# A change to a kernel

A Trainium2 kernel in raw Bass for eight cores. Each change is traced through the code before it is run; then its result is given, and at the end why.

## The inputs

From the reference program:

~~~python
D_MODEL = 1024
BATCH = 8
SEQ = 4096
DEPTH = 2
PLE_DIM = 256
N_MIXERS = 2
N_GLA_LAYERS = (DEPTH + 1) // 2
N_SWA_LAYERS = DEPTH // 2
GLA_HEADS = 4
GLA_DK = D_MODEL // 2 // GLA_HEADS
GLA_DV = D_MODEL // GLA_HEADS
GLA_LOWRANK = 16
GLA_TAU = 16.0
GLA_CHUNK = 64
GLA_IN_COLS = 2 * GLA_HEADS * GLA_DK + 2 * GLA_HEADS * GLA_DV + GLA_LOWRANK
SWA_HEAD_DIM = 64
SWA_Q_HEADS = D_MODEL // SWA_HEAD_DIM
SWA_KV_HEADS = 4
SWA_WINDOW = 128
SWA_BLOCK = 128
SWA_IN_COLS = (SWA_Q_HEADS + 2 * SWA_KV_HEADS) * SWA_HEAD_DIM
D_FF = 4 * D_MODEL
DEEPNORM_ALPHA = (2.0 * DEPTH) ** 0.25
DEEPNORM_BETA = (8.0 * DEPTH) ** -0.25
LN_EPS = 1e-5
RMS_EPS = 1e-5
kernel_name = 'hybrid_gla_swa_sink_deepnorm'
def setup_inputs(seed: int = 0) -> dict:
    key = jax.random.key(seed)
    ks = jax.random.split(key, 22)
    nrm = jax.random.normal
    f32 = jnp.float32
    D = D_MODEL
    x = nrm(ks[0], (BATCH, SEQ, D), f32)
    p = nrm(ks[1], (DEPTH, BATCH, SEQ, PLE_DIM), f32)
    gla_w_in = nrm(ks[2], (N_GLA_LAYERS, D, GLA_IN_COLS), f32) * D ** -0.5
    gla_w_gk_up = nrm(ks[3], (N_GLA_LAYERS, GLA_LOWRANK, GLA_HEADS * GLA_DK), f32) * GLA_LOWRANK ** -0.5
    gla_b_gk = 0.1 * nrm(ks[4], (N_GLA_LAYERS, GLA_HEADS * GLA_DK), f32)
    gla_norm_g = 1.0 + 0.02 * nrm(ks[5], (N_GLA_LAYERS, GLA_DV), f32)
    gla_w_out = nrm(ks[6], (N_GLA_LAYERS, GLA_HEADS * GLA_DV, D), f32) * (GLA_HEADS * GLA_DV) ** -0.5 * DEEPNORM_BETA
    swa_w_qkv = nrm(ks[7], (N_SWA_LAYERS, D, SWA_IN_COLS), f32) * D ** -0.5
    swa_b_qkv = 0.02 * nrm(ks[8], (N_SWA_LAYERS, SWA_IN_COLS), f32)
    swa_sinks = 0.5 * nrm(ks[9], (N_SWA_LAYERS, SWA_Q_HEADS), f32)
    swa_w_out = nrm(ks[10], (N_SWA_LAYERS, SWA_Q_HEADS * SWA_HEAD_DIM, D), f32) * (SWA_Q_HEADS * SWA_HEAD_DIM) ** -0.5 * DEEPNORM_BETA
    swa_b_out = 0.02 * nrm(ks[11], (N_SWA_LAYERS, D), f32)
    mlp_w_up = nrm(ks[12], (DEPTH, D, D_FF), f32) * D ** -0.5
    mlp_w_down = nrm(ks[13], (DEPTH, D_FF, D), f32) * D_FF ** -0.5 * DEEPNORM_BETA
    ln1_g = 1.0 + 0.02 * nrm(ks[14], (DEPTH, D), f32)
    ln1_b = 0.02 * nrm(ks[15], (DEPTH, D), f32)
    ln2_g = 1.0 + 0.02 * nrm(ks[16], (DEPTH, D), f32)
    ln2_b = 0.02 * nrm(ks[17], (DEPTH, D), f32)
    ple_w_proj = nrm(ks[18], (DEPTH, PLE_DIM, D), f32) * PLE_DIM ** -0.5
    ple_w_gate = nrm(ks[19], (DEPTH, D, D), f32) * D ** -0.5
    ple_b_gate = 0.02 * nrm(ks[20], (DEPTH, D), f32)
    return {'x': x, 'p': p,
            'gla_w_in': gla_w_in, 'gla_w_gk_up': gla_w_gk_up, 'gla_b_gk': gla_b_gk,
            'gla_norm_g': gla_norm_g, 'gla_w_out': gla_w_out,
            'swa_w_qkv': swa_w_qkv, 'swa_b_qkv': swa_b_qkv, 'swa_sinks': swa_sinks,
            'swa_w_out': swa_w_out, 'swa_b_out': swa_b_out,
            'mlp_w_up': mlp_w_up, 'mlp_w_down': mlp_w_down,
            'ln1_g': ln1_g, 'ln1_b': ln1_b, 'ln2_g': ln2_g, 'ln2_b': ln2_b,
            'ple_w_proj': ple_w_proj, 'ple_w_gate': ple_w_gate, 'ple_b_gate': ple_b_gate}
~~~

## The kernel

This version passes the check below. Parts that the changes do not touch are left out, as marked.

~~~python
from contextlib import ExitStack
import numpy as np
import concourse.bass as bass
import concourse.mybir as mybir
from concourse.bass_utils import run_bass_kernel_spmd
F32 = mybir.dt.float32
BF16 = mybir.dt.bfloat16
AF = mybir.ActivationFunctionType
ALU = mybir.AluOpType
D = 1024
SEQ = 4096
NB = 8
G = 512
NT = G // 128
NG = SEQ // G
NJ = 2 * NG
UW = 4096
ALPHA = float((2.0 * 2) ** 0.25)
LN_EPS = 1e-5
RMS_EPS = 1e-5
GLA_TAU = 16.0
HALF_LN = -0.6931471805599453
QSCALE = float(128 ** -0.5)
SLOTS = 7
def _fm(W):
    K, M = W.shape
    kc, mc = K // 128, M // 128
    return np.ascontiguousarray(W.reshape(kc, 128, mc, 128).transpose(1, 2, 0, 3)).reshape(128, mc * kc * 128)
def _tm(W, width):
    K, M = W.shape
    kc, nh = K // 128, M // width
    return np.ascontiguousarray(W.reshape(kc, 128, nh, width).transpose(1, 2, 0, 3)).reshape(128, nh * kc * width)
def _hperm():
    cols = []
    for c in range(2):
        for j in range(4):
            for hd in (8 * c + j, 8 * c + 4 + j):
                cols.extend(range(hd * 64, hd * 64 + 64))
    return np.array(cols)
# ... lines 40 to 43 left out
UNITS = (L0_UNITS, L1_UNITS)
NU = L0_N + L1_N
SM_BGK, SM_BQ, SM_BK, SM_SNK, SM_ROW, SM_LNC = 0, 4, 12, 14, 22, 278
SM_W = SM_LNC + 64
# ... lines 48 to 90 left out
def prep_core(x, p):
    T = x.shape[0]
    ng = T // G
    xt = np.ascontiguousarray(x.reshape(ng, G, 8, 128).transpose(0, 3, 2, 1)).reshape(ng, 128, 8 * G)
    pt = np.ascontiguousarray(p.reshape(2, ng, G, 2, 128).transpose(0, 1, 4, 3, 2)).reshape(2, ng, 128, 2 * G)
    return dict(x=np.ascontiguousarray(x), xt=xt, pt=pt)
def layer_of(j):
    return j // NG
def group_of(j):
    return j % NG
def on_act(kind, *key):
    if kind == "up":
        return key[1] % 4 != 3
    if kind == "tr":
        return key[2] % 2 == 1
    if kind == "nrm":
        return key[2] % 2 == 0
    if kind in ("v", "hp"):
        return key[1] % 2 == 0
    return key[1] % 2 == 1
SHARED_UP = 4
HALVED = ("up", "tr", "nrm", "v", "hp", "hc", "ot")
def up_steps(j, m0, m1):
    return [[("up", j, m)] for m in range(m0, m1)]
def down_steps(j):
    out = [[("dn", j, half, uu, t)] for half in range(2) for uu in range(4) for t in range(NT)]
    for t in range(1, NT):
        out[-NT + t].append(("rst", j, 2, t - 1))
    out[-2].append(("nrm", j, 2, 0))
    out[-1].append(("nrm", j, 2, 1))
    return out
def post_steps(j):
    out = [(("rst", j, 2, 3), 0), (("nrm", j, 2, 2), 0), (("nrm", j, 2, 3), 0)]
    for q in range(4):
        out.append((("tr", j, 2, q), 0.5 if q else 4.0))
        out.append((("res", j, 2, q), 0))
    hand = layer_of(j) == 0
    for i in range(2 * NT):
        out.append((("gt", j, i // 2, i % 2), 0.8 if i else 2.0))
        if i:
            out.append((("gb", j, (i - 1) // 2, (i - 1) % 2), 0))
        if hand and i and i % 2 == 0:
            out.append((("hc", j, i // 2 - 1), 0))
        if hand and i > 3 and i % 2 == 0:
            out.append((("hp", j, i // 2 - 2), 0.2))
    out.append((("gb", j, NT - 1, 1), 1.0))
    if j + 1 < NJ:
        out.append((("lp", j + 1), 0))
    if hand:
        out += [(("hc", j, NT - 1), 0), (("hp", j, NT - 2), 0.3), (("hp", j, NT - 1), 2.0)]
    return out
def tail_steps(j, last_half):
    out = last_half
    out += [(("res", j, 1, 0), 0), (("nrm", j, 1, 3), 0), (("res", j, 1, 1), 0)]
    out += [(("tr", j, 1, q), 0.5 if q else 3.0) for q in range(4)]
    out += [(("res", j, 1, 2), 0), (("res", j, 1, 3), 0)]
    return out
def wo_steps(j, t):
    out = [(("wo", j, t, 0), 0.7), (("wo", j, t, 1), 0.7)]
    if t:
        out.insert(1, (("nrm", j, 1, t - 1), 0))
    out.append((("rst", j, 1, t), 0))
    return out
def dense0_steps(j):
    out = [(("gkl", j), 0.6), (("da", j, 0), 0.6), (("da", j, 1), 0)]
    out += [(("v", j, 0, 0), 0.6), (("db", j, 0), 0), (("db", j, 1), 0), (("v", j, 1, 0), 0.6), (("dc", j, 0), 0), (("dc", j, 1), 0)]
    out += [(("v", j, t, 0), 0.6) for t in (2, 3)]
    out += [((k, j, hd), 0.6) for hd in (0, 1) for k in ("q", "k")]
    out += [(("da", j, 2), 0), (("da", j, 3), 0)]
    out += [(("v", j, 0, 1), 0.6), (("db", j, 2), 0), (("db", j, 3), 0), (("v", j, 1, 1), 0.6), (("dc", j, 2), 0), (("dc", j, 3), 0)]
    out += [(("v", j, t, 1), 0.6) for t in (2, 3)]
    out += [((k, j, hd), 0.6) for hd in (2, 3) for k in ("q", "k")]
    out.append((("lh", j), 0))
    late = []
    for half in range(2):
        for t in range(NT):
            out += [(("ra", j, t, half), 0.6)] + late
            late = [(("rb", j, t, half), 0)]
    return out + late
def scan0_steps(j):
    out = [(("kh", j, 0), 0.8), (("ab", j, 0), 0.8), (("kh", j, 1), 0.6), (("ab", j, 1), 0.8)]
    for t in range(NT):
        out += [(("c1", j, t), 1.0), (("c2", j, t), 0), (("sb", j, t), 0)]
        if t:
            proj = wo_steps(j, t - 1)
            out += [(proj[0][0], 1.0)] + proj[1:-2] + [(("og", j, t), 0), (proj[-2][0], 0.3), proj[-1]]
        else:
            out += [(("og", j, t), 0)]
        if t + 2 < NT:
            out += [(("ab", j, t + 2), 1.0), (("kh", j, t + 2), 0.4)]
        out.append((("ot", j, t), 1.2 if t else 2.2))
    last = wo_steps(j, NT - 1)
    last[0] = (last[0][0], 1.5)
    return tail_steps(j, out + last)
def pre1_steps(j):
    out = [(("lh", j), 0)]
    out += [(("q1", j, cc), 1.0) for cc in range(8)]
    out += [(("k1", j, m), 1.0) for m in range(2)]
    out += [(("v1", j, t), 0.8) for t in range(NT)]
    out += [(("bo", j, t), 0) for t in range(NT)]
    nu = 2 * NT
    for u in range(nu + 1):
        if u < nu:
            out.append((("sc", j, u, 0), 1.0))
        if u:
            out += [(("va", j, u - 1), 1.0), (("vb", j, u - 1), 0)]
        if u > 2:
            t, half = (u - 3) // 2, (u - 3) % 2
            out.append((("wo", j, t, half), 0.2))
            if half:
                out.append((("rst", j, 1, t), 0))
            elif t:
                out.append((("nrm", j, 1, t - 1), 0))
        if u:
            out.append((("vc", j, u - 1), 0))
        if u < nu:
            out.append((("sc", j, u, 1), 1.0))
    out.append((("kv", j), 0))
    last = wo_steps(j, NT - 1)
    last[0] = (last[0][0], 1.5)
    return tail_steps(j, out + last)
def woven(main, side, ahead):
    total = sum(gap for _, gap in side)
    rate = (len(main) - ahead) / total if total else 0
    out, at, due = [], 0, 0.0
    for step, gap in side:
        due += gap * rate
        while at < int(due + 1e-6):
            out += main[at]
            at += 1
        out.append(step)
    for m in main[at:]:
        out += m
    return out
def pre_steps(j):
    if layer_of(j):
        return pre1_steps(j)
    dense = dense0_steps(j)
    if j == 2:
        dense = [(step, gap / 4) for step, gap in dense]
    return dense + scan0_steps(j)
def by_group(side):
    out = []
    for step, gap in side:
        if gap or not out:
            out.append([])
        out[-1].append(step)
    return out
def first_jobs():
    out = [("lx", 0), ("lx", 1)] + [s for s, _ in dense0_steps(0)]
    out.insert(out.index(("v", 0, 2, 1)), ("lp", 0))
    out += woven(by_group(dense0_steps(1)), scan0_steps(0), 2)
    out += woven(up_steps(0, 0, 16), scan0_steps(1), 1)
    for k in range(SHARED_UP):
        for group in up_steps(1, 4 * k, 4 * k + 4) + (up_steps(0, 16 + 4 * k, 20 + 4 * k) if k < 4 else []):
            out += group
    for group in down_steps(0):
        out += group
    return out
def whole_order():
    out = first_jobs()
    casts = 0
    for j in range(1, NJ):
        side = [(("lx", j + 1), 0)] + post_steps(j - 1)
        if j + 1 < NJ:
            side += pre_steps(j + 1)
        else:
            side = side[1:]
        main = up_steps(j, 4 * SHARED_UP if j == 1 else 0, 32) + down_steps(j)
        if 2 <= j < 7:
            for at in (4, 16, 28, 40, 52):
                if casts < L1_N:
                    main[at].append(("bg", casts))
                    casts += 1
        out += woven(main, side, 3)
    assert casts == L1_N
    return out + [s for s, _ in post_steps(NJ - 1)]
def unit_of(step):
    kind, j = step[0], step[1] if len(step) > 1 else None
    if j == 1 and (kind in ("v", "q", "k", "ra", "wo") or kind == "up" and step[2] < 4 * SHARED_UP):
        j = 0
    if kind == "up":
        return j, f"up{step[2] // 4}"
    if kind == "dn":
        return j, f"dn{step[2] * 4 + step[3]}"
    if kind == "gt":
        return j, f"gt{step[3]}"
    if kind == "v":
        return j, f"v{step[3]}"
    if kind in ("q", "k"):
        return j, f"{kind}0"
    if kind == "ra":
        return j, f"r{step[3]}"
    if kind == "wo":
        return j, f"wo{step[3]}"
    if kind == "q1":
        return j, f"q{step[2] // 4}"
    if kind in ("k1", "v1"):
        return j, "kv0"
    return None
def block_id(unit):
    j, name = unit
    return UNITS[layer_of(j)][name.rstrip("0123456789")] + int(name.lstrip("abcdefghijklmnopqrstuvwxyz")) + (L0_N if layer_of(j) else 0)
def ring_plan(order):
    first, last = {}, {}
    for i, step in enumerate(order):
        u = unit_of(step)
        if u is not None:
            first.setdefault(u, i)
            last[u] = i
    place, behind = {}, {}
    free = [(-1, s) for s in range(SLOTS)]
    for u in sorted(first, key=first.get):
        at, slot = min(free)
        free.remove((at, slot))
        place[u] = slot
        behind.setdefault(at, []).append(u)
        free.append((last[u], slot))
    return place, behind, first
class Reached:
    def __init__(self):
        self.value = {}
    def __call__(self, name, n):
        if n <= self.value.get(name, 0):
            return False
        self.value[name] = n
        return True
PE_SEMS = ["up", "dn", "tr", "gt", "pj", "hp", "gkl", "da", "v", "q", "k", "ra", "ab", "kh", "c1", "c2", "ot", "wo", "q1", "k1", "v1", "sc", "va"]
DVE_SEMS = ["ini", "up", "dn", "bst", "mv", "nmr", "nrm", "tr", "gt", "pj", "gb", "hc", "hp", "gkl", "db", "v", "q", "k", "rb", "ab", "sf", "og", "ot",
            "wo", "q1", "v1", "sc", "vd", "vc", "car"]
ACT_SEMS = ["ini", "relu", "up", "lnv", "rst", "nrm", "tr", "res", "gt", "hc", "hp", "da1", "da", "dx", "db", "v", "ra", "kh", "ssq", "lns", "c1", "sb", "ot", "k1", "sc", "vl", "vb"]
POOL_SEMS = ["ini", "rm", "res", "dc", "rb", "bo", "sc", "kv"]
def build_nc():
    order = whole_order()
    place, behind, first = ring_plan(order)
    kept = {}
    for i, step in enumerate(order):
        if step[0] in ("v", "q", "k", "ra") and step[1] == 1:
            kept.setdefault(unit_of(step), i)
    store_at = {}
    for u, i in first.items():
        store_at.setdefault(kept.get(u, i), []).append(u)
    seen, fresh = set(), set()
    for u in sorted(first, key=first.get):
        if layer_of(u[0]) == 0 and block_id(u) not in seen:
            seen.add(block_id(u))
            fresh.add(u)
# ... lines 338 to 348 left out
    def stores_before(u):
        return stored[u]
    number, count = {}, {}
    for step in order:
        names = [step]
        if step[0] in HALVED:
# ... lines 355 to 358 left out
    def N(kind, *key):
        return number.get((kind,) + key, 0)
    def evicted(kind, *key):
        if on_act(kind, *key):
            return "act_" + kind, N(kind + "A", *key)
        return "dve_" + kind, N(kind + "D", *key)
    dn_number = {}
    for step in order:
        if step[0] == "dn" and step[3] == 3:
            dn_number[step[1], step[2], step[4]] = len(dn_number) + 1
    def dn_count(j, half, t):
        return dn_number[j, half, t]
    ups = [step for step in order if step[0] == "up"]
    lnr_uses = []
    for step in order:
# ... lines 374 to 379 left out
    x_d = nc.dram_tensor("x", [SEQ, D], F32, kind="ExternalInput").ap()
    xt_d = nc.dram_tensor("xt", [NG, 128, 8 * G], F32, kind="ExternalInput").ap()
    pt_d = nc.dram_tensor("pt", [2, NG, 128, 2 * G], F32, kind="ExternalInput").ap()
    ws_d = nc.dram_tensor("ws", [NU, 128, UW], F32, kind="ExternalInput").ap()
    wpj_d = nc.dram_tensor("wpj", [2, 128, 2048], F32, kind="ExternalInput").ap()
    lnr_d = nc.dram_tensor("lnr", [4, 128, 2 * D], F32, kind="ExternalInput").ap()
    bor_d = nc.dram_tensor("bor", [128, D], F32, kind="ExternalInput").ap()
    wgl_d = nc.dram_tensor("wgl", [128, 256], F32, kind="ExternalInput").ap()
    wgu_d = nc.dram_tensor("wgu", [128, 512], F32, kind="ExternalInput").ap()
    sm_d = nc.dram_tensor("small", [128, SM_W + 256], F32, kind="ExternalInput").ap()
    bgr_d = nc.dram_tensor("bgr", [128, 2 * D], F32, kind="ExternalInput").ap()
    y_d = nc.dram_tensor("y", [SEQ, D], F32, kind="ExternalOutput").ap()
    wsb_d = nc.dram_tensor("wsb", [NU, 128, UW], BF16).ap()
    h1_d = nc.dram_tensor("hmid", [SEQ, D], F32).ap()
    xt1_d = nc.dram_tensor("xtmid", [NG, 128, 8 * G], BF16).ap()
    bos_d = nc.dram_tensor("bos", [128, D], F32).ap()
    st = ExitStack()
    with st:
        def sb(name, shape, dt):
            return st.enter_context(nc.sbuf_tensor(name, shape, dt))
        h_tok = [sb(f"h{c}", [128, NT, D], F32) for c in range(2)]
        xT = [sb(f"xT{c}", [128, 8, G], BF16) for c in range(2)]
        NAR = 32
# ... lines 403 to 420 left out
        mask2 = sb("mask2", [128, 2, 128], BF16)
# ... lines 422 to 433 left out
        ps = [st.enter_context(nc.psum_tensor(f"ps{i}", [128, 512], F32)) for i in range(8)]
        psb = [p_[:].bitcast(BF16) for p_ in ps]
        S = {}
        for e, kinds in (("pe", PE_SEMS), ("dve", DVE_SEMS), ("act", ACT_SEMS), ("pool", POOL_SEMS)):
            for k in kinds:
                S[f"{e}_{k}"] = st.enter_context(nc.semaphore(f"{e}_{k}"))
# ... lines 440 to 442 left out
        for n in dma_names:
            S[n] = st.enter_context(nc.semaphore(n))
        A_Q, A_K, A_V, A_G, A_X, A_KH, A_A, A_OG, A_S, A_P = 0, 4, 8, 16, 24, 24, 28, 30, 16, 8
        def blk(c, i, n=1):
            return ar[c][:, i * 512:(i + n) * 512]
        def xin(c, kc):
            return blk(c, A_X + kc)
        def gate(c, t):
            return blk(c, A_G + 2 * t, 2)
        def p_blk(c, u, kt, hl):
            return blk(c, A_P + (u % 4) * 4 + kt * 2 + hl)
        def heads(ap):
            return ap.rearrange("p (j i) -> p j i", j=4)
        def slot_of(step):
            return ring[place[unit_of(step)]]
        def load_of(step):
            return landed[unit_of(step)]
        def chain(j):
            return j % 2
        def ln_col(j, w):
            return SM_LNC + layer_of(j) * 32 + (w - 1) * 16
        def half_of(i):
            return slice(i * 512, (i + 1) * 512)
        def tile_of(t):
            return slice(t * 128, (t + 1) * 128)
        side = {}
        turn = 0
        for step in order:
# ... lines 471 to 487 left out
        def bank_of(step):
            if step[0] == "up":
                return step[2] % 4
            if step[0] == "dn":
                return step[4]
            return side[step]
        def input_ready(j):
            return ("lx" if layer_of(j) == 0 else "lm") + str(chain(j)), 16 * (group_of(j) // 2 + 1)
        def hid_ready(j, m):
            return (("act_up", N("upA", j, m)), ("dve_up", N("upD", j, m)))
        def rows_ready(j, t):
            return f"lh{chain(j)}{t}", 16 * (j // 2 + 1)
        def normed(j, w):
            return N("trA", j, w, 3), N("trD", j, w, 2)
        last_gt = lambda j: N("gt", j, NT - 1, 1)
        with nc.Block() as block:
            @block.tensor
            def _(pe):
                due = Reached()
                empty = {b: ("dve_ini", 0) for b in range(8)}
                for step in order:
# ... lines 509 to 788 left out
                    elif kind == "sc":
# ... lines 790 to 792 left out
                        if due("dve_q1", N("q1", j, 7)):
                            pe.wait_ge(S["dve_q1"], N("q1", j, 7))
                        if due("act_k1", N("k1", j, 1)):
                            pe.wait_ge(S["act_k1"], N("k1", j, 1))
                        if due("dve_car", 1):
                            pe.wait_ge(S["dve_car"], 1)
                        if due("pool_kv", N("kv", j - 1)):
                            pe.wait_ge(S["pool_kv"], N("kv", j - 1))
                        for hl in range(2):
                            name, n = empty[b0 + hl]
                            if due(name, n):
                                pe.wait_ge(S[name], n)
                        for hl in range(2):
                            pp = slice(hl * 64, hl * 64 + 64)
                            q_ap = heads(blk(c, cp * 4, 4)[pp, :])[:, :, tile_of(t)]
                            ins = pe.matmul(ps[b0 + hl][:], lhsT=kT[pp, cp, tile_of(t + kt)], rhs=q_ap, start=True, stop=True)
                            empty[b0 + hl] = ("act_sc", 2 * N(*step) - 1 + hl)
                        ins.then_inc(S["pe_sc"], 1)
                    elif kind == "va":
                        _, j, u = step
                        c, b0 = chain(j), bank_of(step)
                        t, cp = u // 2, u % 2
                        if due("dve_v1", N("v1", j, t)):
                            pe.wait_ge(S["dve_v1"], N("v1", j, t))
                        if due("dve_sc", N("sc", j, u, 1)):
                            pe.wait_ge(S["dve_sc"], N("sc", j, u, 1))
                        if due("pool_sc", N("sc", j, u, 1)):
                            pe.wait_ge(S["pool_sc"], N("sc", j, u, 1))
                        for b in (b0, b0 + 1):
                            name, n = empty[b]
                            if due(name, n):
                                pe.wait_ge(S[name], n)
                        for kt in range(2):
                            for hl in range(2):
                                vc = cp * 192 + hl * 128
                                pe.matmul(ps[b0][hl * 64:hl * 64 + 64, :], lhsT=v_sb[:, t + kt, vc:vc + 64], rhs=p_blk(c, u, kt, hl), start=(kt == 0), stop=(kt == 1))
                        for kt in range(2):
                            for hl in range(2):
                                vc = cp * 192 + 64
                                ins = pe.matmul(ps[b0 + 1][hl * 64:hl * 64 + 64, :], lhsT=v_sb[:, t + kt, vc:vc + 64], rhs=p_blk(c, u, kt, hl), start=(kt == 0), stop=(kt == 1))
                        empty[b0] = ("dve_vc", N("vc", j, u))
                        empty[b0 + 1] = ("dve_vd", N("va", j, u))
                        ins.then_inc(S["pe_va"], 1)
            @block.vector
            def _(dve):
# ... lines 838 to 844 left out
                dve.wait_ge(S["c_small"], 16)
                dve.tensor_scalar(out=nbgk[:], in0=small[:, SM_BGK:SM_BGK + 4], scalar1=-1.0, scalar2=None, op0=ALU.mult).then_inc(S["dve_ini"], 1)
                xnb_free = {t: ("pe_tr", 0) for t in range(NT)}
                halves = 0
                for step in order:
                    kind = step[0]
                    if kind == "up" and not on_act(*step):
                        _, j, m = step
                        c, b = chain(j), bank_of(step)
                        if due("act_relu", N(*step)):
                            dve.wait_ge(S["act_relu"], N(*step))
                        dve.tensor_tensor(out=blk(c, m), in0=tmpa[m % 2][:], in1=ps[b][:], op=ALU.mult).then_inc(S["dve_up"], 1)
                    elif kind == "dn" and step[3] == 3:
                        _, j, half, uu, t = step
# ... lines 859 to 862 left out
                        if due("pool_res", N("res", j, 1, t)):
                            dve.wait_ge(S["pool_res"], N("res", j, 1, t))
                        dve.scalar_tensor_tensor(out=hs, in0=hs, scalar=ALPHA, in1=ps[b][:], op0=ALU.mult, op1=ALU.add).then_inc(S["dve_dn"], 1)
                        n = dn_count(j, half, t)
                        if due("dve_dn", n):
# ... lines 868 to 874 left out
                    elif kind == "nrm":
                        _, j, w, t = step
                        c = chain(j)
                        if due("act_rst", N("rst", j, w, t)):
                            dve.wait_ge(S["act_rst"], N("rst", j, w, t))
                        dve.tensor_scalar(out=nmr[c][:, t:t + 1], in0=mv[c][:, t, 0:1], scalar1=rstd[c][:, t:t + 1], scalar2=-1.0, op0=ALU.mult, op1=ALU.mult).then_inc(S["dve_nmr"], 1)
                        if not on_act(*step):
                            name, n = xnb_free[t]
                            if due(name, n):
                                dve.wait_ge(S[name], n)
                            dve.tensor_scalar(out=xnb[:, t, :], in0=h_tok[c][:, t, :], scalar1=mv[c][:, t, 0:1], scalar2=rstd[c][:, t:t + 1], op0=ALU.subtract, op1=ALU.mult).then_inc(S["dve_nrm"], 1)
                        xnb_free[t] = ("pe_tr", N("tr", j, w, 3))
                    elif kind == "tr" and not on_act(*step):
# ... lines 888 to 908 left out
                    elif kind == "gb":
# ... lines 910 to 913 left out
                        if due("act_gt", N("gt", j, t, half)):
                            dve.wait_ge(S["act_gt"], N("gt", j, t, half))
                        if due("pe_pj", N(*step)):
                            dve.wait_ge(S["pe_pj"], N(*step))
                        dve.scalar_tensor_tensor(out=sg[:], in0=sg[:], scalar=1.0, in1=ps[b][:], op0=ALU.add, op1=ALU.mult).then_inc(S["dve_pj"], 1)
                        if due("pool_res", N("res", j, 2, t)):
                            dve.wait_ge(S["pool_res"], N("res", j, 2, t))
                        if due("dve_pj", N(*step)):
                            dve.wait_ge(S["dve_pj"], N(*step))
                        dve.scalar_tensor_tensor(out=hs, in0=sg[:], scalar=0.5, in1=hs, op0=ALU.mult, op1=ALU.add).then_inc(S["dve_gb"], 1)
                    elif kind == "hc":
                        _, j, t = step
# ... lines 926 to 944 left out
                    elif kind == "db":
                        _, j, hd = step
                        X, E = fbuf[(hd % 2) * 2], fbuf[(hd % 2) * 2 + 1]
# ... lines 948 to 964 left out
                    elif kind == "k":
                        _, j, hd = step
                        if due("pe_k", N(*step)):
                            dve.wait_ge(S["pe_k"], N(*step))
                        dve.tensor_tensor(out=blk(chain(j), A_K + hd), in0=ps[bank_of(step)][:], in1=fbuf[(hd % 2) * 2][:], op=ALU.mult).then_inc(S["dve_k"], 1)
                    elif kind == "rb":
                        _, j, t, half = step
                        sg = fbuf[(half * NT + t) % 4]
                        if due("act_ra", N("ra", j, t, half)):
                            dve.wait_ge(S["act_ra"], N("ra", j, t, half))
                        dve.scalar_tensor_tensor(out=sg[:], in0=sg[:], scalar=1.0, in1=ps[bank_of(("ra", j, t, half))][:], op0=ALU.add, op1=ALU.mult).then_inc(S["dve_rb"], 1)
                    elif kind == "ab":
                        _, j, t = step
                        if due("pool_ini", 2):
                            dve.wait_ge(S["pool_ini"], 2)
                        if due("pe_ab", N(*step)):
                            dve.wait_ge(S["pe_ab"], N(*step))
                        dve.tensor_tensor(out=heads(blk(chain(j), A_A + t % 2)), in0=heads(ps[bank_of(step)][:]), in1=mask2[:, 1:2, :].broadcast_to([128, 4, 128]), op=ALU.mult).then_inc(S["dve_ab"], 1)
                    elif kind == "c2":
                        _, j, t = step
# ... lines 985 to 987 left out
                        if due("pool_dc", N("dc", j, 3)):
                            dve.wait_ge(S["pool_dc"], N("dc", j, 3))
                        if due("dve_ini", 2):
                            dve.wait_ge(S["dve_ini"], 2)
# ... lines 992 to 1003 left out
                    elif kind == "og":
# ... lines 1005 to 1009 left out
                        if due("pool_rb", N("rb", j, t, 1)):
                            dve.wait_ge(S["pool_rb"], N("rb", j, t, 1))
                        if due("pe_ot", N("ot", j, t) - 1):
                            dve.wait_ge(S["pe_ot"], N("ot", j, t) - 1)
# ... lines 1014 to 1018 left out
                    elif kind == "ot" and not on_act(*step):
                        _, j, t = step
                        c = chain(j)
                        if due("sx" + str(c), 16 * (j // 2)):
                            dve.wait_ge(S["sx" + str(c)], 16 * (j // 2))
                        if due("pe_ot", N(*step)):
                            dve.wait_ge(S["pe_ot"], N(*step))
                        dve.tensor_copy(out=xT[c][:, :, tile_of(t)], in_=psb[bank_of(step)].rearrange("p (k i) -> p k i", k=8)).then_inc(S["dve_ot"], 1)
                    elif kind == "wo":
# ... lines 1028 to 1035 left out
                        if due("pool_bo", N("bo", j, t)):
                            dve.wait_ge(S["pool_bo"], N("bo", j, t))
                        dve.scalar_tensor_tensor(out=hs, in0=hs, scalar=ALPHA, in1=ps[b][:], op0=ALU.mult, op1=ALU.add).then_inc(S["dve_wo"], 1)
                        if due("dve_wo", N(*step)):
                            dve.wait_ge(S["dve_wo"], N(*step))
# ... lines 1041 to 1046 left out
                    elif kind == "q1":
                        _, j, cc = step
                        if due("pe_q1", N(*step)):
                            dve.wait_ge(S["pe_q1"], N(*step))
                        dve.tensor_scalar(out=blk(chain(j), cc), in0=ps[bank_of(step)][:], scalar1=small[:, SM_BQ + cc:SM_BQ + cc + 1], scalar2=0.125, op0=ALU.add, op1=ALU.mult).then_inc(S["dve_q1"], 1)
                    elif kind == "k1" and step == ("k1", NG, 0):
                        if due("act_sb", N("sb", NG - 1, NT - 1)):
                            dve.wait_ge(S["act_sb"], N("sb", NG - 1, NT - 1))
                        if due("pe_c2", N("c2", NG - 1, NT - 1)):
                            dve.wait_ge(S["pe_c2"], N("c2", NG - 1, NT - 1))
                        dve.memset(v_sb, 1.0).then_inc(S["dve_car"], 1)
                        dve.wait_ge(S["dve_car"], 1)
                        for i in (0, 2, 3, 5):
                            dve.memset(v_sb[:, 0, i * 64:(i + 1) * 64], 0.0)
                        dve.memset(kT[:, :, 0:128], 0.0).then_inc(S["dve_car"], 1)
                    elif kind == "v1":
                        _, j, t = step
                        if due("pe_v1", N(*step)):
                            dve.wait_ge(S["pe_v1"], N(*step))
                        if due("dve_car", 2):
                            dve.wait_ge(S["dve_car"], 2)
                        if due("c_rows", 32):
                            dve.wait_ge(S["c_rows"], 32)
                        if due("pool_kv", N("kv", j - 1)):
                            dve.wait_ge(S["pool_kv"], N("kv", j - 1))
                        dve.tensor_tensor(out=v_sb[:, t + 1, :].rearrange("p (c a e) -> p c a e", c=2, a=3)[:, :, 0:3:2, :], in0=ps[bank_of(step)][:, 0:256].rearrange("p (c a e) -> p c a e", c=2, a=2),
                                          in1=small[:, SM_ROW:SM_ROW + 256].rearrange("p (c a e) -> p c a e", c=2, a=2), op=ALU.add).then_inc(S["dve_v1"], 1)
                    elif kind == "sc":
                        _, j, u, kt = step
                        pb = p_blk(chain(j), u, kt, 0)
                        if due("pool_ini", 3):
                            dve.wait_ge(S["pool_ini"], 3)
                        if due("act_sc", 2 * N(*step) - 1):
                            dve.wait_ge(S["act_sc"], 2 * N(*step) - 1)
                        dve.tensor_tensor(out=heads(pb), in0=heads(pb), in1=mask2[:, kt:kt + 1, :].broadcast_to([128, 4, 128]), op=ALU.mult).then_inc(S["dve_sc"], 1)
                    elif kind == "va":
                        _, j, u = step
                        b0, cp, dn = bank_of(step), u % 2, fbuf[(u % 2) * 2]
                        if due("act_ini", 1):
                            dve.wait_ge(S["act_ini"], 1)
                        if due("pe_va", N(*step)):
                            dve.wait_ge(S["pe_va"], N(*step))
                        dve.tensor_tensor(out=heads(dn[:]), in0=heads(ps[b0 + 1][:]), in1=esink[:, cp * 4:(cp + 1) * 4].unsqueeze(2).broadcast_to([128, 4, 128]), op=ALU.add).then_inc(S["dve_vd"], 1)
                    elif kind == "vc":
                        _, j, u = step
                        c, b0, cp, dn = chain(j), bank_of(("va", j, u)), u % 2, fbuf[(u % 2) * 2]
                        if due("act_vb", N("vb", j, u)):
                            dve.wait_ge(S["act_vb"], N("vb", j, u))
                        dve.tensor_tensor(out=xT[c][:, cp * 4:(cp + 1) * 4, tile_of(u // 2)], in0=heads(ps[b0][:]), in1=heads(dn[:]), op=ALU.mult).then_inc(S["dve_vc"], 1)
            @block.scalar
            def _(act):
                due = Reached()
                act.wait_ge(S["c_small"], 16)
                act.activation(out=esink[:], in_=small[:, SM_SNK:SM_SNK + 8], func=AF.Exp).then_inc(S["act_ini"], 1)
                act.wait_ge(S["c_bo"], 16)
                act.mul(out=lnr[:, 1, :], in_=lnr[:, 0, :], mul=1.0 / ALPHA).then_inc(S["act_ini"], 1)
                xnb_free = {t: ("pe_tr", 0) for t in range(NT)}
                for step in order:
                    kind = step[0]
                    if kind == "up":
                        _, j, m = step
                        c, b, i = chain(j), bank_of(step), m % 2
# ... lines 1109 to 1115 left out
                        if on_act(*step):
                            if due("act_relu", N(*step)):
                                act.wait_ge(S["act_relu"], N(*step))
                            act.activation(out=blk(c, m), in_=tmpa[i][:], func=AF.Square).then_inc(S["act_up"], 1)
                    elif kind == "rst":
                        _, j, w, t = step
# ... lines 1122 to 1152 left out
                    elif kind == "res":
                        _, j, w, t = step
                        c = chain(j)
                        if due("dve_nmr", N("nrm", j, w, t)):
                            act.wait_ge(S["dve_nmr"], N("nrm", j, w, t))
                        if not on_act("nrm", j, w, t):
                            if due("dve_nrm", N("nrmD", j, w, t)):
# ... lines 1160 to 1185 left out
                    elif kind == "da":
                        _, j, hd = step
                        X = fbuf[(hd % 2) * 2]
# ... lines 1189 to 1195 left out
                        if hd < 2 and j == 1:
                            if due("pool_rb", N("rb", 0, NT - 1, 1)):
                                act.wait_ge(S["pool_rb"], N("rb", 0, NT - 1, 1))
                        if due("pe_da", N(*step)):
                            act.wait_ge(S["pe_da"], N(*step))
# ... lines 1201 to 1204 left out
                    elif kind == "dc":
                        _, j, hd = step
                        X, E = fbuf[(hd % 2) * 2], fbuf[(hd % 2) * 2 + 1]
# ... lines 1208 to 1305 left out
            def _(pool):
                due = Reached()
                def cast_blocks(units):
                    for u in units:
                        slot = place[u]
                        if u in fresh:
                            pool.dma_start(out=ring[slot][:], in_=ws_d[block_id(u)]).then_inc(S[f"cast{slot}"], 16)
                def rows_next(turn):
                    if turn < len(lnr_uses):
                        if lnr_uses[turn][0] == "bo":
                            pool.dma_start(out=lnr[:, 0, :], in_=bos_d[:, :]).then_inc(S["lnr"], 16)
                        else:
                            _, j, w = lnr_uses[turn]
                            pool.dma_start(out=lnr[:].rearrange("p a d -> p (a d)"), in_=lnr_d[layer_of(j) * 2 + w - 1]).then_inc(S["lnr"], 16)
                pool.dma_start(out=wgl[:].rearrange("p k j -> p (k j)"), in_=wgl_d[:, :]).then_inc(S["c_wgl"], 16)
                pool.dma_start(out=wub[:], in_=wgu_d[:, :]).then_inc(S["c_wub"], 16)
                pool.dma_start(out=blk(0, A_X, 8), in_=xt_d[0]).then_inc(S["lx0"], 16)
                cast_blocks(behind[-1][:3])
                pool.wait_ge(S["dve_ini"], 1)
                pool.affine_select(out=identb[:], in_=identb[:], pattern=[[-1, 128]], compare_op=ALU.is_equal, fill=0.0, base=0, channel_multiplier=1).then_inc(S["pool_ini"], 1)
                pool.affine_select(out=mask2[:, 1, :], in_=mask2[:, 1, :], pattern=[[1, 128]], compare_op=ALU.is_ge, fill=0.0, base=0, channel_multiplier=-1).then_inc(S["pool_ini"], 1)
                pool.affine_select(out=mask2[:, 0, :], in_=mask2[:, 0, :], pattern=[[-1, 128]], compare_op=ALU.is_gt, fill=0.0, base=0, channel_multiplier=1).then_inc(S["pool_ini"], 1)
                cast_blocks(behind[-1][3:6])
                pool.dma_start(out=blk(1, A_X, 8), in_=xt_d[1]).then_inc(S["lx1"], 16)
                cast_blocks(behind[-1][6:])
                pool.wait_ge(S["c_bos"], 16)
                rows_next(0)
                for i, step in enumerate(order):
                    kind = step[0]
                    if kind == "lx" and 2 <= step[1] < NG:
                        _, j = step
                        c = chain(j)
                        if due("pe_dn", N("dn", j - 2, 1, 3, NT - 1)):
                            pool.wait_ge(S["pe_dn"], N("dn", j - 2, 1, 3, NT - 1))
                        pool.dma_start(out=blk(c, A_X, 8), in_=xt_d[group_of(j)]).then_inc(S[f"lx{c}"], 16)
                    elif kind == "bg":
                        _, k = step
# ... lines 1343 to 1351 left out
                    elif kind == "lp":
                        _, j = step
                        layer = layer_of(j)
                        if j:
                            if due("pe_pj", N("gb", j - 1, NT - 1, 1)):
                                pool.wait_ge(S["pe_pj"], N("gb", j - 1, NT - 1, 1))
                            if due("dve_gt", N("gt", j - 1, NT - 1, 1)):
                                pool.wait_ge(S["dve_gt"], N("gt", j - 1, NT - 1, 1))
                        pool.dma_start(out=pT[:].rearrange("p k t -> p (k t)"), in_=pt_d[layer, group_of(j)]).then_inc(S["pT"], 16)
                        if j in (0, NG):
# ... lines 1362 to 1368 left out
                    elif kind == "rb":
# ... lines 1370 to 1375 left out
                        pool.tensor_tensor(out=blk(chain(j), A_G + 2 * t + half).rearrange("p (a e) -> p a e", a=2), in0=sg[:].rearrange("p (a e) -> p a e", a=2),
                                           in1=small[:, SM_ROW:SM_ROW + 256].unsqueeze(1).broadcast_to([128, 2, 256]), op=ALU.mult).then_inc(S["pool_rb"], 1)
                    elif kind == "res":
                        _, j, w, t = step
# ... lines 1380 to 1382 left out
                        if due("act_res", N(*step)):
                            pool.wait_ge(S["act_res"], N(*step))
                        pool.tensor_tensor(out=h_tok[c][:, t, :], in0=h_tok[c][:, t, :], in1=lnr[:, 0, :], op=ALU.mult).then_inc(S["pool_rm"], 1)
                        if due("pool_rm", N(*step)):
                            pool.wait_ge(S["pool_rm"], N(*step))
# ... lines 1388 to 1390 left out
                                pool.wait_ge(S["pool_res"], N(*step))
                            rows_next(turn + 1)
                    elif kind == "bo":
                        _, j, t = step
                        c, turn = chain(j), lnr_turn[("bo", j)]
                        name, n = rows_ready(j, t)
                        if due(name, n):
                            pool.wait_ge(S[name], n)
                        if due("lnr", 16 * (turn + 1)):
                            pool.wait_ge(S["lnr"], 16 * (turn + 1))
                        pool.tensor_tensor(out=h_tok[c][:, t, :], in0=h_tok[c][:, t, :], in1=lnr[:, 0, :], op=ALU.add).then_inc(S["pool_bo"], 1)
                        if t == NT - 1:
                            if due("pool_bo", N(*step)):
                                pool.wait_ge(S["pool_bo"], N(*step))
                            rows_next(turn + 1)
                    elif kind == "sc":
                        _, j, u, kt = step
                        pb = p_blk(chain(j), u, kt, 1)
                        if due("act_sc", 2 * N(*step)):
                            pool.wait_ge(S["act_sc"], 2 * N(*step))
                        pool.tensor_tensor(out=heads(pb), in0=heads(pb), in1=mask2[:, kt:kt + 1, :].broadcast_to([128, 4, 128]), op=ALU.mult).then_inc(S["pool_sc"], 1)
                    elif kind == "kv":
                        _, j = step
                        if due("pe_va", N("va", j, 2 * NT - 1)):
                            pool.wait_ge(S["pe_va"], N("va", j, 2 * NT - 1))
                        pool.tensor_copy(out=kT[:, :, 0:128], in_=kT[:, :, G:G + 128])
                        pool.tensor_copy(out=v_sb[:, 0, :], in_=v_sb[:, NT, :]).then_inc(S["pool_kv"], 1)
                    for u in behind.get(i, ()):
                        if u in fresh:
                            slot = place[u]
                            name = "pe_" + kind
                            if due(name, N(*step)):
                                pool.wait_ge(S[name], N(*step))
                            if due(f"wb{slot}", 16 * stores_before(u)):
                                pool.wait_ge(S[f"wb{slot}"], 16 * stores_before(u))
                            pool.dma_start(out=ring[slot][:], in_=ws_d[block_id(u)]).then_inc(S[f"cast{slot}"], 16)
            @block.sync
            def _(sp):
# ... lines 1429 to 1434 left out
                for i, step in enumerate(order):
                    kind = step[0]
                    if kind == "lx" and step[1] >= NG:
# ... lines 1438 to 1442 left out
                        if due(f"sx{group_of(j) % 2}", n):
                            sp.wait_ge(S[f"sx{group_of(j) % 2}"], n)
                        sp.dma_start(out=blk(c, A_X, 8), in_=xt1_d[group_of(j)]).then_inc(S[f"lm{c}"], 16)
                    elif kind == "lh":
                        _, j = step
                        c, g = chain(j), group_of(j)
                        if j == NG:
                            if due("pool_rb", N("rb", NG - 1, NT - 1, 1)):
                                sp.wait_ge(S["pool_rb"], N("rb", NG - 1, NT - 1, 1))
                            sp.dma_start(out=small[:, SM_ROW:SM_ROW + 256], in_=sm_d[:, SM_ROW:SM_ROW + 256]).then_inc(S["c_rows"], 16)
                        for t in range(NT):
# ... lines 1454 to 1465 left out
                    elif kind == "hp" and step[2] == NT - 1:
# ... lines 1467 to 1470 left out
                        if due("dve_hp", N("hpD", j, 3)):
                            sp.wait_ge(S["dve_hp"], N("hpD", j, 3))
                        sp.dma_start(out=xt1_d[group_of(j)], in_=xT[c][:].rearrange("p k t -> p (k t)")).then_inc(S[f"sx{c}"], 16)
                    for u in store_at.get(i, ()):
                        if u in fresh:
# ... lines 1476 to 1497 left out
                for c in range(2):
                    for t in range(NT):
                        sp.wait_ge(S[f"sh{c}{t}"], 16 * NG)
    return nc
def kernel(**inputs):
    shared = prep_shared(inputs)
    x = np.asarray(inputs["x"], np.float32)
    p = np.asarray(inputs["p"], np.float32)
    nc = build_nc()
    in_maps = []
    for c in range(NB):
        m = dict(shared)
        m.update(prep_core(x[c], p[:, c]))
        in_maps.append(m)
    res = run_bass_kernel_spmd(nc, in_maps, core_ids=list(range(NB)))
    return np.stack([r["y"] for r in res.results], axis=0).astype(np.float32)
~~~

## The check

Each version is built for the chip and then run in the instruction-level simulator with its race detector on. The run must end, and the outputs must be finite and agree with the reference within bounds. A version can fail by a data race, a semaphore race, a deadlock, NaN or inf, wrong values, a read of memory that it has not written, or a refusal by the build. The simulator fills memory that was never written with NaN and refuses most reads of bytes that still belong to an earlier tile.

## Change 1, to the kernel above

~~~diff
--- before.py
+++ after.py
@@ -121,12 +121,13 @@
     return out
 def post_steps(j):
     out = [(("rst", j, 2, 3), 0), (("nrm", j, 2, 2), 0), (("nrm", j, 2, 3), 0)]
-    for q in range(4):
-        out.append((("tr", j, 2, q), 0.5 if q else 4.0))
-        out.append((("res", j, 2, q), 0))
+    out += [(("tr", j, 2, q), 0.6 if q else 4.0) for q in range(4)]
+    out += [(("res", j, 2, 0), 0.4), (("res", j, 2, 1), 0.6), (("res", j, 2, 2), 1.5)]
     hand = layer_of(j) == 0
     for i in range(2 * NT):
-        out.append((("gt", j, i // 2, i % 2), 0.8 if i else 2.0))
+        out.append((("gt", j, i // 2, i % 2), 0.8 if i else 0.6))
+        if i == 1:
+            out.append((("res", j, 2, 3), 0))
         if i:
             out.append((("gb", j, (i - 1) // 2, (i - 1) % 2), 0))
         if hand and i and i % 2 == 0:
@@ -141,14 +142,14 @@
     return out
 def tail_steps(j, last_half):
     out = last_half
-    out += [(("res", j, 1, 0), 0), (("nrm", j, 1, 3), 0), (("res", j, 1, 1), 0)]
+    out.append((("nrm", j, 1, 3), 0))
     out += [(("tr", j, 1, q), 0.5 if q else 3.0) for q in range(4)]
-    out += [(("res", j, 1, 2), 0), (("res", j, 1, 3), 0)]
+    out.append((("res", j, 1, 3), 0))
     return out
 def wo_steps(j, t):
     out = [(("wo", j, t, 0), 0.7), (("wo", j, t, 1), 0.7)]
     if t:
-        out.insert(1, (("nrm", j, 1, t - 1), 0))
+        out[1:1] = [(("nrm", j, 1, t - 1), 0), (("res", j, 1, t - 1), 0)]
     out.append((("rst", j, 1, t), 0))
     return out
 def dense0_steps(j):
@@ -184,14 +185,14 @@
     return tail_steps(j, out + last)
 def pre1_steps(j):
     out = [(("lh", j), 0)]
-    out += [(("q1", j, cc), 1.0) for cc in range(8)]
-    out += [(("k1", j, m), 1.0) for m in range(2)]
-    out += [(("v1", j, t), 0.8) for t in range(NT)]
+    out += [(("q1", j, cc), 0.9) for cc in range(8)]
+    out += [(("k1", j, m), 0.9) for m in range(2)]
+    out += [(("v1", j, t), 0.7) for t in range(NT)]
     out += [(("bo", j, t), 0) for t in range(NT)]
     nu = 2 * NT
     for u in range(nu + 1):
         if u < nu:
-            out.append((("sc", j, u, 0), 1.0))
+            out.append((("sc", j, u, 0), 1.2))
         if u:
             out += [(("va", j, u - 1), 1.0), (("vb", j, u - 1), 0)]
         if u > 2:
@@ -200,11 +201,11 @@
             if half:
                 out.append((("rst", j, 1, t), 0))
             elif t:
-                out.append((("nrm", j, 1, t - 1), 0))
+                out += [(("nrm", j, 1, t - 1), 0), (("res", j, 1, t - 1), 0)]
         if u:
             out.append((("vc", j, u - 1), 0))
         if u < nu:
-            out.append((("sc", j, u, 1), 1.0))
+            out.append((("sc", j, u, 1), 1.1))
     out.append((("kv", j), 0))
     last = wo_steps(j, NT - 1)
     last[0] = (last[0][0], 1.5)
@@ -256,6 +257,7 @@
             side += pre_steps(j + 1)
         else:
             side = side[1:]
+            side, held = side[:-8], side[-8:]
         main = up_steps(j, 4 * SHARED_UP if j == 1 else 0, 32) + down_steps(j)
         if 2 <= j < 7:
             for at in (4, 16, 28, 40, 52):
@@ -264,7 +266,9 @@
                     casts += 1
         out += woven(main, side, 3)
     assert casts == L1_N
-    return out + [s for s, _ in post_steps(NJ - 1)]
+    last = [s for s, _ in post_steps(NJ - 1)]
+    at = last.index(("tr", NJ - 1, 2, 0))
+    return out + last[:at] + [s for s, _ in held] + last[at:]
 def unit_of(step):
     kind, j = step[0], step[1] if len(step) > 1 else None
     if j == 1 and (kind in ("v", "q", "k", "ra", "wo") or kind == "up" and step[2] < 4 * SHARED_UP):
@@ -319,7 +323,7 @@
 DVE_SEMS = ["ini", "up", "dn", "bst", "mv", "nmr", "nrm", "tr", "gt", "pj", "gb", "hc", "hp", "gkl", "db", "v", "q", "k", "rb", "ab", "sf", "og", "ot",
             "wo", "q1", "v1", "sc", "vd", "vc", "car"]
 ACT_SEMS = ["ini", "relu", "up", "lnv", "rst", "nrm", "tr", "res", "gt", "hc", "hp", "da1", "da", "dx", "db", "v", "ra", "kh", "ssq", "lns", "c1", "sb", "ot", "k1", "sc", "vl", "vb"]
-POOL_SEMS = ["ini", "rm", "res", "dc", "rb", "bo", "sc", "kv"]
+POOL_SEMS = ["ini", "rm", "res", "dc", "rb", "bo", "kv"]
 def build_nc():
     order = whole_order()
     place, behind, first = ring_plan(order)
@@ -816,8 +820,6 @@
                             pe.wait_ge(S["dve_v1"], N("v1", j, t))
                         if due("dve_sc", N("sc", j, u, 1)):
                             pe.wait_ge(S["dve_sc"], N("sc", j, u, 1))
-                        if due("pool_sc", N("sc", j, u, 1)):
-                            pe.wait_ge(S["pool_sc"], N("sc", j, u, 1))
                         for b in (b0, b0 + 1):
                             name, n = empty[b]
                             if due(name, n):
@@ -1073,12 +1075,12 @@
                                           in1=small[:, SM_ROW:SM_ROW + 256].rearrange("p (c a e) -> p c a e", c=2, a=2), op=ALU.add).then_inc(S["dve_v1"], 1)
                     elif kind == "sc":
                         _, j, u, kt = step
-                        pb = p_blk(chain(j), u, kt, 0)
+                        pb = blk(chain(j), A_P + (u % 4) * 4 + kt * 2, 2).rearrange("p (a i) -> p a i", a=8)
                         if due("pool_ini", 3):
                             dve.wait_ge(S["pool_ini"], 3)
-                        if due("act_sc", 2 * N(*step) - 1):
-                            dve.wait_ge(S["act_sc"], 2 * N(*step) - 1)
-                        dve.tensor_tensor(out=heads(pb), in0=heads(pb), in1=mask2[:, kt:kt + 1, :].broadcast_to([128, 4, 128]), op=ALU.mult).then_inc(S["dve_sc"], 1)
+                        if due("act_sc", 2 * N(*step)):
+                            dve.wait_ge(S["act_sc"], 2 * N(*step))
+                        dve.tensor_tensor(out=pb, in0=pb, in1=mask2[:, kt:kt + 1, :].broadcast_to([128, 8, 128]), op=ALU.mult).then_inc(S["dve_sc"], 1)
                     elif kind == "va":
                         _, j, u = step
                         b0, cp, dn = bank_of(step), u % 2, fbuf[(u % 2) * 2]
@@ -1090,6 +1092,8 @@
                     elif kind == "vc":
                         _, j, u = step
                         c, b0, cp, dn = chain(j), bank_of(("va", j, u)), u % 2, fbuf[(u % 2) * 2]
+                        if due(f"sx{c}", 16 * (NG // 2)):
+                            dve.wait_ge(S[f"sx{c}"], 16 * (NG // 2))
                         if due("act_vb", N("vb", j, u)):
                             dve.wait_ge(S["act_vb"], N("vb", j, u))
                         dve.tensor_tensor(out=xT[c][:, cp * 4:(cp + 1) * 4, tile_of(u // 2)], in0=heads(ps[b0][:]), in1=heads(dn[:]), op=ALU.mult).then_inc(S["dve_vc"], 1)
@@ -1403,12 +1407,6 @@
                             if due("pool_bo", N(*step)):
                                 pool.wait_ge(S["pool_bo"], N(*step))
                             rows_next(turn + 1)
-                    elif kind == "sc":
-                        _, j, u, kt = step
-                        pb = p_blk(chain(j), u, kt, 1)
-                        if due("act_sc", 2 * N(*step)):
-                            pool.wait_ge(S["act_sc"], 2 * N(*step))
-                        pool.tensor_tensor(out=heads(pb), in0=heads(pb), in1=mask2[:, kt:kt + 1, :].broadcast_to([128, 4, 128]), op=ALU.mult).then_inc(S["pool_sc"], 1)
                     elif kind == "kv":
                         _, j = step
                         if due("pe_va", N("va", j, 2 * NT - 1)):
~~~

### Trace

1. Hunks, in order.
- `post_steps`: four `tr` together, then `res` 0 to 2; `res(j,2,3)` follows the second `gt`. Touches `h_tok`, `lnr`, `act_res`, `pool_res`.
- `tail_steps`, `wo_steps`, `pre1_steps`: `res(j,1,t-1)` moves next to `nrm(j,1,t-1)`; only `res` 3 stays in the tail; gaps change.
- `whole_order`: the last eight side steps of trip 15 are held and put before `("tr", 15, 2, 0)`.
- `pool_sc` is dropped: its name, PE's wait, the Pool branch. DVE masks both `hl` halves, 1024 columns.
- `vc` gains a wait for `sx{c}` at 64.

2. Is every `res` still issued once?
- `wo_steps(j, 0)` is `[wo0, wo1, rst]`; for t = 1 it is `[wo0, nrm 0, res 0, wo1, rst 1]`.
- `scan0_steps` uses `proj[1:-2]`: empty for tile 0, `[nrm, res]` for later tiles; `proj[-2]` is still `wo1` and `proj[-1]` is `rst`.
- Layer 0 gets `res` 0 and 1 in the loop, 2 in `last`, 3 in the tail.
- Layer 1: u = 3..8 gives t = 0,0,1,1,2,2, so `res` 0 at u = 5, 1 at u = 7, 2 in `last`, 3 in the tail. Four each.
- `post_steps` gives 0, 1, 2, then 3 at i = 1.

3. Can an early `res` spoil the input of a normalisation? ACT's `res` follows `act.wait_ge(S["dve_nmr"], ...)`, and for odd t a wait on `dve_nrm`, so DVE's reads of `h_tok` have ended. For even t, ACT's own `nrm` stands earlier in its queue, and `res` waits for its `act_nrm`. `rstd` was written by ACT itself, but DVE waited for `act_rst` before `dve_nmr` rose, so that read after write is fenced by a round trip. The `wo` of tile t writes tile t of `h_tok`, while `res` touches t-1. Next, Pool waits `act_res` before its multiply and `pool_rm` before its add. `dn` waits `pool_res` at `N("res", j, 1, t)`; `gb` waits it at `N("res", j, 2, t)`. `res(j,2,3)` stands before `gb(0,0)`, far ahead of `gb(3,0)`. These values come from the new order.

4. Does the moved `res` meet the wrong `lnr` rows?
- `lnr` holds one pair of rows; `rows_next(turn + 1)` runs at the last tile of a use, and uses are in order.
- Interleaving two uses would be fatal. In a trip the side list holds all of `post_steps(j-1)` (all w = 2), then `bo(j+1)`, then `res(j+1,1,0..3)`.
- `main` holds no `res` and no `bo`. In `first_jobs`, `scan0_steps(0)` ends before `scan0_steps(1)`.
- The held eight contain no `res` (step 5), and `res(14,2,3)` remains in the side list.
- The uses stay contiguous, with t = 3 last in each.

5. What are the held eight? `post_steps(14)` is layer 1, so `hand` is false. The end of the list reads `gt(2,1), gb(2,0), gt(3,0), gb(2,1), gt(3,1), gb(3,0), gb(3,1), lp(15)`: exactly eight. They land after `rst(15,2,3)`, `nrm(15,2,2)`, `nrm(15,2,3)`.
- `gt(2,0)` stays in the side list and its `gb` is held; no other `gt` or `gb` lies between, so its gate buffer has no other printed user in that stretch.
- `lp(15)` waits for `gb(14,3,1)` on `pe_pj`, which precedes it, and comes before every `gb(15)`.
- The held `gt` reads `xT[0]`; group 15 writes `xT[1]`, and its `tr` comes after.

6. Does holding `gt0` and `gt1` of group 14 starve the weight ring? `ring_plan` takes the earliest-freed of seven slots, and would go wrong only if the freeing step came after the first use. Trip 15 has two held units plus one `up` or `dn` unit at a time, each used four steps in a row. Five slots cycle, so a free slot always has an earlier index. The other trips' live units are not extended by moving `res`, which has no unit.

7. Is `xnb` overwritten before transposing? `nrm(j,2,0)` and `nrm(j,2,1)` sit in the last two main groups. `woven(main, side, 3)` leaves the last three main groups until the last positive gap, which is `tr(j+1,1,3)`; the items after it have gap 0. So the transposes precede. Gap changes cancel in `rate`. In trip 15 the side has only w = 2 steps of group 14.

8. Is the wide mask correct and legal? For u = 7, kt = 1: block 8 + 12 + 2 = 22, two blocks, 22 and 23, columns 11264 to 12287. `p_blk(c,7,1,0)` is 22 and `p_blk(c,7,1,1)` is 23: the same bytes. View `[128, 8, 128]` with `i` = 128 matches the mask broadcast to `[128, 8, 128]`. Both inputs are in SBUF from partition 0, the same quadrant. DVE waits `act_sc` at `2 * N(*step)`, which is the second half's increment; ACT is FIFO, so the first half is done too. `pool_ini` 3 covers both masks.

9. What did Pool's removed waits cover? PE's `va` needs `dve_sc` at `N("sc", j, u, 1)`; both kt and both halves are now DVE's, so that one wait suffices. Pool's branch waited `act_sc`; the next reader on Pool is `kv`, copying `kT` and `v_sb`. It waits `pe_va` of u = 7, and PE had waited `act_k1` and `dve_v1` earlier, so the writers are ordered. ACT's reuse of a P block at u + 4 is in a left-out branch; it cannot be checked whether that named `pool_sc`.

10. Can the new `vc` wait hang or be met wrongly? Chain c has four layer 0 groups, each storing once with 16: total 64 = `16 * (NG // 2)`. For j = 8 the fourth `sx0` store is that of group 6, in `post_steps(6)`, which precedes `pre_steps(8)` in the same side list. For j = 9, `post_steps(7)` precedes likewise. DVE's `hp` parts precede its `vc`, and SP waits only for them at that step. The full total leaves no ambiguity about which increment meets it, and it orders the `xT` overwrite behind the store's read.

11. Are PSUM banks and deadlock affected? Side banks are assigned in left-out lines from the order; PE's `empty[b]` follows the same order. The sc and va records name `act_sc`, `dve_vc`, `dve_vd`, none of them Pool. Every moved step still waits only for steps earlier in the shared order, which all queues follow, so no cycle forms.

12. Weighing. No fault follows from the printed lines. The riskiest new access is DVE's in-place mask of the second half, closed by `dve.wait_ge(S["act_sc"], 2 * N(*step))` ahead and `dve_sc` behind; next is the early `res` write, closed by `dve_nmr`, `dve_nrm` and `act_nrm`. What remains is left-out code (the ACT `sc` branch, the bank and row tables). The forecast is a pass.

Verdict before the run: it passes the check (chance of passing: 87 in 100).

### Result

The version passed the check. It also gave the right result on a Trainium2 chip.

## Why change 1 passed

A near version failed with a data race:

~~~text
RaceCondition: Single-core race (core 0)
WRITE(xT1) without proper synchronization with prior op READ(xT1) that updates sx1 to 64, but this WRITE only waited on sx1 >= 48. The prior op is SDMA packets on HWDGE queue of SP (qSPDynamicHW) engines 0,1,2,3,4,5,6,7,8,9,10,11,12,13,14,15 (#294 on engine 0).
Prior Instruction I-31060 :  SP DMACopy out=[dt.bfloat16@xtmid_set+3670016:[[4096, 128], [1, 4096]]] in=[dt.bfloat16@xT1_set:[[4096, 128], [1, 4096]]] queue=qSPDynamicHW mode=Copy oob_is_err=True cce_op=AluOpType.bypass single_packet=False ant_dge_precooked=True  update:S[sx1]+=16
[cut]
~~~

From that version to this one:

~~~diff
--- before.py
+++ after.py
@@ -1093,4 +1093,6 @@
                         _, j, u = step
                         c, b0, cp, dn = chain(j), bank_of(("va", j, u)), u % 2, fbuf[(u % 2) * 2]
+                        if due(f"sx{c}", 16 * (NG // 2)):
+                            dve.wait_ge(S[f"sx{c}"], 16 * (NG // 2))
                         if due("act_vb", N("vb", j, u)):
                             dve.wait_ge(S["act_vb"], N("vb", j, u))
~~~

The passing version holds because each write of `xT[c]` by `vc` in layer 1 now waits for the last layer 0 store that reads that buffer. SP issues `sp.dma_start(out=xt1_d[group_of(j)], in_=xT[c]...)` and adds 16 to `sx{c}`. Each chain has four layer 0 groups, so the last read is over only at 64, which is `16 * (NG // 2)`. On DVE the printed layer 0 wait, in `ot`, asks for `16 * (j // 2)`: 48 at j = 7.

The near version lacks the two added lines. Its message names the reader: the store at `xtmid` offset 3670016, which is 7 × 524288, so group 7, raising `sx1` to 64. The write waited only for 48. The message is cut before naming the writer; likely it is `vc` of j = 9.

The rule, from the DMA skill page: only the full count tells that a DMA has finished, so the overwriting engine must be ordered after it, here by its own wait. The wait cannot hang: `post_steps(7)` precedes `pre_steps(9)` in trip 8, and the store waits for earlier steps.

The kernel before the change has the same `vc` write without this wait. No printed line orders it there directly. The dropped `pool_sc` wait may have done so: on Pool, `bo` of j = 9, which waits for rows that SP's `lh` step loads after the store, came before the first `sc`, and PE's `va` waited for that `sc`. The lines that issue those loads are left out, so this stays an inference.

The trace in hindsight. Step 10 decided it: it summed four stores of 16 to 64, saw that the stores of groups 6 and 7 precede the `vc` of j = 8 and of j = 9, and said the wait "orders the `xT` overwrite behind the store's read".

One sentence of step 5 is false: `gb(14,1,1)` and `gt(14,2,1)` do lie between `gt(14,2,0)` and its `gb`. It does no harm, because holding the eight steps leaves the order among the `gt` and `gb` steps of group 14 as it was. In step 10, "SP waits only for them" is not shown: lines of that SP branch are left out, and `on_act` gives the `hp` of even tiles to ACT. Step 12 named the in-place mask as the riskiest access, while the near run and its repair point to the `vc` write as the place that broke.

Steps 3, 9 and 11 rested partly on left-out lines: the writer of `rstd`, the ACT `sc` branch, the bank table. The simulator pass finds no race there, and the chip run gave the right result.

To carry over. When a change reorders steps or drops a wait around a buffer that a DMA store reads, check that the engine writing it next is ordered after the last store, by its own wait for the full count or through other engines' waits, not only after the count needed by an earlier reuse.
